# A change to a kernel

A Trainium2 kernel in raw Bass. Each change is traced through the code before it is run; then its result is given, and at the end why.

## The inputs

From the reference program:

~~~python
D_MODEL = 2048
BATCH = 1
SEQ = 256
DEPTH = 2
N_HEADS = 32
HEAD_DIM = 64
SWA_KV_HEADS = 4
SWA_WINDOW = 128
Q_BLOCK = 128
NSA_KV_HEADS = 4
CMP_LEN = 32
CMP_STRIDE = 16
CMP_HIDDEN = 512
SEL_LEN = 64
SEL_TOPK = 16
NSA_WINDOW = 512
D_FF = 5632
CONV_WIDTH = 3
RMS_EPS = 1e-6
MASK_VALUE = -1e30
FORCE_VALUE = 1e30
N_MIXERS = 2
N_SWA_LAYERS = (DEPTH + 1) // 2
N_NSA_LAYERS = DEPTH // 2
SWA_IN = N_HEADS * HEAD_DIM + 2 * SWA_KV_HEADS * HEAD_DIM
NSA_IN = N_HEADS * HEAD_DIM + 6 * NSA_KV_HEADS * HEAD_DIM + 3 * N_HEADS
F32 = jnp.float32
kernel_name = 'hybrid_swa_sink_nsa_convffn'
_drawn_inputs = setup_inputs
def setup_inputs(seed: int = 0) -> dict:
    key = jax.random.key(seed)
    ks = iter(jax.random.split(key, 32))
    def rnd(shape, scale):
        return jax.random.normal(next(ks), shape, jnp.float32) * scale
    HD = N_HEADS * HEAD_DIM
    return {
        'x': rnd((BATCH, SEQ, D_MODEL), 1.0),
        'norm_g': 1.0 + rnd((DEPTH, 4, D_MODEL), 0.02),
        'swa_w_in': rnd((N_SWA_LAYERS, D_MODEL, SWA_IN), D_MODEL ** -0.5),
        'swa_b_in': rnd((N_SWA_LAYERS, SWA_IN), 0.02),
        'swa_sinks': rnd((N_SWA_LAYERS, N_HEADS), 0.5),
        'swa_w_o': rnd((N_SWA_LAYERS, HD, D_MODEL), HD ** -0.5),
        'swa_b_o': rnd((N_SWA_LAYERS, D_MODEL), 0.02),
        'nsa_w_in': rnd((N_NSA_LAYERS, D_MODEL, NSA_IN), D_MODEL ** -0.5),
        'nsa_cmp_pe': rnd((N_NSA_LAYERS, 2, CMP_LEN, HEAD_DIM), 0.1),
        'nsa_cmp_w1': rnd((N_NSA_LAYERS, 2, CMP_LEN * HEAD_DIM, CMP_HIDDEN), (CMP_LEN * HEAD_DIM) ** -0.5),
        'nsa_cmp_b1': rnd((N_NSA_LAYERS, 2, CMP_HIDDEN), 0.02),
        'nsa_cmp_w2': rnd((N_NSA_LAYERS, 2, CMP_HIDDEN, HEAD_DIM), CMP_HIDDEN ** -0.5),
        'nsa_cmp_b2': rnd((N_NSA_LAYERS, 2, HEAD_DIM), 0.02),
        'nsa_w_o': rnd((N_NSA_LAYERS, HD, D_MODEL), HD ** -0.5),
        'ffn_w_gate': rnd((DEPTH, D_MODEL, D_FF), D_MODEL ** -0.5),
        'ffn_w_up': rnd((DEPTH, D_MODEL, D_FF), D_MODEL ** -0.5),
        'ffn_conv_w': rnd((DEPTH, CONV_WIDTH, D_FF), CONV_WIDTH ** -0.5),
        'ffn_conv_b': rnd((DEPTH, D_FF), 0.02),
        'ffn_w_down': rnd((DEPTH, D_FF, D_MODEL), D_FF ** -0.5),
    }
def setup_inputs(seed=0):
    import zlib
    import numpy as np
    out = dict(_drawn_inputs(seed))
    spreads = {}
    factors = {'nsa_cmp_b1': 6.862, 'nsa_cmp_b2': 4.131, 'ffn_conv_b': 3.557}
    for name, (base, spread) in spreads.items():
        noise = np.random.default_rng([zlib.crc32(name.encode()), seed]).standard_normal(out[name].shape)
        drawn = base * np.exp(spread * noise) if base else spread * noise
        out[name] = jnp.asarray(drawn.astype(out[name].dtype))
    for name, factor in factors.items():
        out[name] = (out[name] * factor).astype(out[name].dtype)
    return out
~~~

## The kernel

This version passes the check below. Parts that the changes do not touch are left out, as marked.

~~~python
from contextlib import ExitStack
import numpy as np
import concourse.bass as bass
from concourse import mybir
F32 = mybir.dt.float32
F32R = mybir.dt.float32r
ALU = mybir.AluOpType
ACT = mybir.ActivationFunctionType
P = 128
S = 256
D = 2048
F = 5632
# ... lines 13 to 16 left out
KT = D // P
FT = F // P
UNIT = 512
UT = UNIT // P
NF = F // UNIT
CK = 2
CW = CK * UNIT
RING = 4
CH = KT // CK
CHF = FT // CK
FC = CK * P
# ... lines 28 to 34 left out
TT = S // P
NP = 16
KV0, Q0, O0, FF0, DN0 = 0, 1, 5, 9, 31
KC1, KS1, KW1, WK1, WV1, Q1, O1, FF1, DN1 = 35, 36, 37, 38, 39, 40, 44, 48, 70
# ... lines 39 to 43 left out
TURNED_SUMS = 2
X_BANKS = 3
BLOCKS = 16
LAG = 2
FIRST_SLOT = 3
# ... lines 49 to 58 stand in the diff
CHUNKS = first_chunk(UNITS)
MIXED_AT = first_chunk(KS1)
def used_up(u, c=CH - 1):
    return MIXED_AT + MIXED.index((u, c)) + 1
# ... lines 63 to 66 left out
def halves_before(u):
    without = [b for base in (O0, DN0, O1, DN1) for b in range(base, base + 4)]
# ... lines 69 to 127 left out
def build_program(nc, x, gains, stream, b_in, b_o, sinks, conv, pe, b1, w2, b2k, b2v, w_gates, out):
    with ExitStack() as ctx:
        def sb(name, shape, dt=F32, c=ctx):
            return c.enter_context(nc.sbuf_tensor(name, [P] + shape if isinstance(shape, list) else shape, dt))
        def sem(name):
            return ctx.enter_context(nc.semaphore(name))
        sets = [ctx.enter_context(nc.psum_tensor(f"set{i}", [P, UT, 512], F32)) for i in range(2)]
# ... lines 135 to 137 left out
        norm_banks = [sets[0], sets[1], sets[0], sets[1], sets[1]]
# ... lines 139 to 174 left out
        with ExitStack() as c:
            bo_rows = sb("bo_rows", [D], F32, c)
            gain_rows = sb("gain_rows", [D], F32, c)
# ... lines 178 to 187 left out
        with ExitStack() as c:
            out_f = sb("out_f", [KT, S], F32, c)
        with ExitStack() as c:
# ... lines 191 to 228 left out
            with ExitStack() as c2:
                wg_raw = sb("wg_raw", [KT, 96], F32, c2)
# ... lines 231 to 254 left out
        half_ready, evacuated = sem("half_ready"), sem("evacuated")
        const_in, late_in, filled = sem("const_in"), sem("late_in"), sem("filled")
        gains_in, rows_in, bo_in = sem("gains_in"), sem("rows_in"), sem("bo_in")
        x_in = [sem(f"x_in{c}") for c in range(CH)]
        post_in = sem("post_in")
        rows_turned = sem("rows_turned")
        q_scaled = sem("q_scaled")
# ... lines 262 to 267 stand in the diff
        r_spread, rnorm_ready = sem("r_spread"), sem("rnorm_ready")
        y_first, y_scaled = sem("y_first"), sem("y_scaled")
        y_part_sum, y_part_ready, y_root, y_inverse = sem("y_part_sum"), sem("y_part_ready"), sem("y_root"), sem("y_inverse")
        k_dup_ready, v_turned, v_ready = sem("k_dup_ready"), sem("v_turned"), sem("v_ready")
# ... lines 272 to 293 left out
        out_ready, out_done = sem("out_ready"), sem("out_done")
        diag_part = sem("diag_part")
# ... lines 296 to 300 left out
        def turn_bank(c, kt, t):
            return 2 if c == 0 and kt == 1 else t if c == 0 else c % 2
        def turned_half(n):
            return [norm_banks[n][:, t, t * P:(t + 1) * P] for t in range(TT)]
        def h_before(n):
            return CH * n
# ... lines 307 to 339 left out
        def before_in_set(u):
            for v in range(u - 1, -1, -1):
                if set_of(v) == set_of(u):
                    return v
            return None
        block = ctx.enter_context(nc.Block())
        @block.sync
        def _(sp):
# ... lines 348 to 353 left out
            def x_chunk(c):
                sp.dma_start(xT[:, c * CK:(c + 1) * CK], x[:, c * CK:(c + 1) * CK]).then_inc(x_in[c], 16)
            x_chunk(0)
            for j in range(CK):
                sp.dma_start(raw[:, 0, j * UNIT:(j + 1) * UNIT],
                             stream[0][:, j * UNIT:(j + 1) * UNIT]).then_inc((raw_first, raw_in[0])[j], 16)
            for s in range(1, RING):
                x_chunk(s)
                sp.dma_start(raw[:, s, :], stream[s]).then_inc(raw_in[s], 16)
            for s in range(RING):
                x_chunk(RING + s)
            sp.dma_start(post_sb[:, 0:4], gains.rearrange("p (n two) k -> p n two k", two=2)[:, :, 1]).then_inc(post_in, 16)
            sp.dma_start(post_sb[:, 4], b_o).then_inc(post_in, 16)
            for s in range(RING):
                sp.wait_ge(lo_ready, s + 1)
                sp.dma_start(raw[:, s, :], stream[RING + s]).then_inc(raw_in[s], 16)
            for dst, src in consts:
                sp.dma_start(dst, src).then_inc(const_in, 16)
            turns = stream.rearrange("(n s) p c -> n s p c", s=RING)
            def fetch_run(lo, hi):
                with sp.Fori(0, (hi - lo) // RING) as n:
                    for s in range(RING):
                        sp.wait_ge(lo_ready, n * RING + (lo - RING + s + 1))
                        sp.dma_start(raw[:, s, :], turns[n + lo // RING, s]).then_inc(raw_in[s], 16)
            def fetch_outputs(o):
                for n, (k, c) in enumerate(PAIR_ORDER):
                    g = first_chunk(o) + n
                    sp.wait_ge(lo_ready, g - RING + 1)
                    sp.dma_start(raw[:, g % RING, :], stream[first_chunk(o + k) + c]).then_inc(raw_in[g % RING], 16)
# ... lines 383 to 385 left out
            for n, (u, c) in enumerate(MIXED):
                g = MIXED_AT + n
                sp.wait_ge(lo_ready, g - RING + 1)
                sp.dma_start(raw[:, g % RING, :], stream[first_chunk(u) + c]).then_inc(raw_in[g % RING], 16)
            fetch_run(MIXED_AT + len(MIXED), first_chunk(O1))
            fetch_outputs(O1)
            fetch_run(first_chunk(O1 + 2), CHUNKS)
# ... lines 393 to 399 stand in the diff
            nc.gpsimd.memset(eps[:], EPS).then_inc(filled, 1)
            nc.gpsimd.memset(ident[:], 0.0).then_inc(filled, 1)
            pool.wait_ge(filled, 3)
            nc.gpsimd.affine_select(out=ident[:], in_=ident[:], compare_op=ALU.not_equal, fill=1.0, base=0,
# ... lines 404 to 422 left out
            def bias_tables(layer):
# ... lines 424 to 427 left out
                for i in range(HPG):
                    slope = float(np.exp2(np.float32(-8.0 * (i + 1) / NH)))
                    step(nc.gpsimd.tensor_scalar(bias[:, i, :], dist[:], slope, 1.0, ALU.mult, ALU.mult))
# ... lines 431 to 464 left out
            for layer in range(2):
                if layer == 1:
                    pool.wait_ge(chunk_used, first_chunk(KC1))
# ... lines 468 to 476 left out
                def normalize(m):
# ... lines 478 to 483 left out
                    pool.sem_inc(passed_pool, 1)
                    ends = (0, P, CAUSAL)
                    for h, s in enumerate(pair_heads(layer, m)):
                        i, kind = attention_items(layer)[s]
                        if kind == "swa":
# ... lines 489 to 492 left out
                            nc.gpsimd.tensor_scalar(e[:, P:S], e[:, P:S], recip[:, n, h, 1:2], 1.0, ALU.mult,
                                                    ALU.mult).then_inc(probs_ready, 1)
# ... lines 495 to 507 left out
                def next_bias(m):
# ... lines 509 to 511 left out
                    for h, s in enumerate(pair_heads(layer, m)):
# ... lines 513 to 516 left out
                        pool.sem_inc(passed_pool, 1)
                        t = bias_c[:].rearrange("p a b n -> p (a b n)") if kind == "cmp" else bias[:, i, :]
                        nc.gpsimd.tensor_scalar(t, t, 0.25, 1.0, ALU.mult, ALU.mult).then_inc(bias_ready, 1)
# ... lines 520 to 536 left out
        def _(pe):
            mm = nc.tensor.matmul
            def chunk(c, last_c, g, slot, u, rhs, width, kt0, at, tile_before=None, spread=0, low_ready=0):
                w = width
                for j in range(CK):
# ... lines 542 to 549 left out
                    if first and low_ready:
                        pe.wait_ge(lo_ready, g + 1)
                        for t in range(UT):
                            if t >= CK and set_of(u) == 0:
                                pe.wait_ge(evacuated, UT * (u - 1) + CK * (t - 1))
                            elif at is not None:
                                pe.wait_ge(evacuated, at + t)
# ... lines 557 to 559 left out
                        for t in range(UT):
                            mm(sets[set_of(u)][:, t, w:2 * w], whi[:, slot, t * P:(t + 1) * P], r[:, w:2 * w], start=False,
                               stop=False)
                        continue
                    if u == KV0 and j == 0 and c < last_c:
# ... lines 565 to 572 left out
                        if c == 0:
                            pe.wait_ge(h_ready, 1)
                            pe.wait_ge(lo_ready, 1)
                        continue
                    for t in range(UT + 1):
                        if t < UT:
                            if tile_before and t % CK == 0:
                                tile_before(c * UT + j * CK + t // CK)
                            if c == 0 and j == 0 and at is not None:
                                pe.wait_ge(evacuated, at + t)
# ... lines 583 to 592 left out
                            if t < UT:
                                high(t)
                            if t > 0:
                                last = low(t - 1)
# ... lines 597 to 603 stand in the diff
                    g0 = first_chunk(u) + c
                    if waits:
                        waits(c)
                    chunk(c, n - 1, more_g + g0, g0 % RING, u, lambda kt: source[:, kt, :], width, CK * c, at,
# ... lines 608 to 610 left out
            def token_chunk(u, k, source, c, g, tile_before=None):
# ... lines 612 to 616 left out
                for m, (j, t, i) in enumerate(turns):
                    kt = CK * c + j
                    cols = slice(j * UNIT, (j + 1) * UNIT)
                    if tile_before and m % 3 == 0:
                        tile_before(m // 3)
                    if kt == 0 and i == 0:
                        pe.wait_ge(evacuated, UT * (u if u == O1 else u - 1))
                    if m == 0:
                        pe.wait_ge(lo_ready, g + 1)
                    part = slice(S * (i == 2) + t * P, S * (i == 2) + (t + 1) * P)
                    w = wlo if i == 1 else whi
                    final = kt == CK * n - 1 and i == 2
                    ins = mm(sets[0][:, CK * (k % 2) + t, :], source[:, kt, part], w[:, g % RING, cols],
# ... lines 630 to 644 left out
                                (lambda tile, n=n: before(n * UT + tile)) if n * UT <= LAST_SLOT else None)
            def turn_x(n, c):
                if n == 0:
                    pe.wait_ge(x_in[c], 16)
# ... lines 649 to 655 stand in the diff
                if n == 4 and c >= UT:
                    pe.wait_ge(out_ready, c - UT + 1)
                for kt in range(CK):
                    for t in range(TT):
                        if c == 0 and 1 <= n < 4:
                            if kt == 0 and t == 1:
                                ins.then_inc(x_half_turned, 1)
                                keep_busy(1)
                                pe.wait_ge(x_half, TT * n)
                            if kt == 1 and t == 0:
                                ins.then_inc(x_half_turned, 1)
                                pe.wait_ge(x_ready, CH * (n - 1) + 1)
                        if n == 0:
                            o = norm_banks[n][:, c % X_BANKS, t * S + kt * P:t * S + (kt + 1) * P]
                            src = xT[:, c * CK + kt, t * P:(t + 1) * P]
                        else:
                            o = norm_banks[n][:, c % UT if n == 4 else turn_bank(c, kt, t), kt * S + t * P:kt * S + (t + 1) * P]
                            src = x_sb[:, c, t, kt * P:(kt + 1) * P]
                        ins = nc.tensor.transpose(o, src, ident[:])
                ins.then_inc(x_turned, 1)
            def h_waits(n):
                def waits(c):
                    if n > 0 and c == 0:
                        pe.wait_ge(h_hi_half, n)
# ... lines 680 to 684 left out
                    elif c + 1 < CH:
                        turn_x(n, c + 1)
                    pe.wait_ge(h_ready, h_before(n) + c + 1)
                return waits
# ... lines 689 to 696 stand in the diff
                    mm(sets[1][:, UT - 1, 0:P], ones[:], ident[:], start=True, stop=True)
            def warm_up():
                for _ in range(FIRST_PRODUCTS):
                    mm(sets[1][:, UT - 1, 0:P], ones[:], ones[:], start=True, stop=True)
            def spread_r(n):
                if n == 0:
                    pe.wait_ge(post_in, 32)
                    nc.tensor.transpose(norm_banks[0][0:5 * KT, UT - 1, S:S + P], post_sb[:].rearrange("p a b -> p (a b)"),
                                        ident[:])
                pe.wait_ge(diag_ready, n + 1)
                mm(norm_banks[n][:, UT - 1, 0:S], ones[:], diag[:].rearrange("p a b -> p (a b)"), start=True,
                   stop=True).then_inc(r_spread, 1)
            def q_chunk(u, c, g, banks, tile_before=None):
                slot = g % RING
                for j in range(CK):
                    kt = CK * c + j
                    r = hs[:, kt, :]
                    if kt == KT - 1 or kt == 0 and u > Q1:
# ... lines 715 to 717 left out
                    for n, (t, i) in enumerate(turns):
                        if tile_before and n % 6 == 0:
                            tile_before(c * UT + j * CK + n // 6)
                        if kt == 0 and n == 0:
                            if u in (Q0 + 1, KW1):
                                pe.wait_ge(rnorm_ready, 1 if u < KW1 else 3)
                            if u in (Q0 + 2, Q0 + 3):
                                pe.wait_ge(evacuated, UT * (u - 1))
                            if u in (Q1, Q1 + 1):
                                pe.wait_ge(evacuated, UT * ((KW1 if u == Q1 else KS1) + 1))
                        if kt == 0 and n in (0, 6) and u in (Q1 + 2, Q1 + 3):
                            pe.wait_ge(evacuated, UT * (u - 1) + (2 if n == 0 else 4))
                        if j == 0 and n == 0:
                            pe.wait_ge(lo_ready, g + 1)
                        cols = slice(j * UNIT + t * P, j * UNIT + (t + 1) * P)
# ... lines 733 to 745 left out
            def attention(layer, host):
# ... lines 747 to 752 left out
                def scores(m, n):
# ... lines 754 to 761 left out
                    if kind == "cmp":
                        for p in range(HPG // 2):
                            pe.wait_ge(evacuated, UT * (q0 + g) + p + 1)
# ... lines 765 to 768 left out
                    if kind == "swa":
                        pe.wait_ge(evacuated, UT * (q0 + g) + i // 2 + 1)
# ... lines 771 to 869 left out
            def compress_chunk(u, c, g):
                n = u - WK1
                if c == 0:
                    pe.wait_ge(block_ready, n + 1)
                    pe.wait_ge(pads_ready, n + 1)
                    pe.wait_ge(evacuated, UT * (KC1 + 1))
# ... lines 876 to 890 left out
            def gate_products(c):
                o = sets[1][0:96, 1, :]
                if c == 0:
                    pe.wait_ge(wg_ready, 1)
                    pe.wait_ge(evacuated, UT * (KC1 + 1))
# ... lines 896 to 955 left out
            for layer in range(2):
# ... lines 957 to 964 left out
                else:
                    turn_x(n, 0)
                    unit(KC1, hs, waits=h_waits(n), tile_before=mid_chunk(n), low_ready=n)
# ... lines 968 to 998 left out
            def tail_tiles(c):
                for kt in range(CK):
                    for t in range(TT):
                        yield (t, slice(kt * P, (kt + 1) * P), sets[1][:, c, kt * S + t * P:kt * S + (t + 1) * P])
# ... lines 1003 to 1016 stand in the diff
        def _(act):
            A = nc.scalar.activation
            def split(g0, more=0, turn=0):
                slot = g0 % RING
# ... lines 1021 to 1023 left out
                A(whi[:, slot, :], raw[:, slot, :], ACT.Copy).then_inc(hi_ready, 1)
            def loop_terms(lp):
                return (lp[0] * lp[1], lp[0] * (lp[1] // RING * 16), lp[0] * lp[2]) if lp else (0, 0, 0)
            def unit_first_half(u, lp=None, bias_of=None, scale=1.0, width=S, by_tile=False):
# ... lines 1028 to 1030 left out
                if bias_of is None:
                    if scale == 1.0 and not by_tile:
                        A(half[:, st, :, 0:width], sets[st][:, :, 0:width], ACT.Copy).then_inc(half_ready, UT)
                    else:
                        for t in range(UT):
                            A(half[:, st, t, :], sets[st][:, t, 0:S], ACT.Copy, scale=scale).then_inc(half_ready, 1)
                else:
                    for t in range(UT):
                        A(half[:, st, t, :], sets[st][:, t, 0:S], ACT.Identity, bias=bias_of(t),
                          scale=scale).then_inc(half_ready, 1)
            def unit(u, evac, lp=None, done=RING, after_split=None, norm_next=False):
                more, turn, _ = loop_terms(lp)
                n = CHF if (DN0 <= u < DN0 + 4 or u >= DN1) else CH
# ... lines 1044 to 1052 left out
            def load_sqrt():
                A(spare[:], eps[:], ACT.Sqrt)
            def take_root(k):
                act.wait_ge(total_sq, k + 1)
                A(root[:], sq_total[:], ACT.Sqrt, bias=eps[:], scale=1.0 / D).then_inc(root_ready, 1)
            def square_x(n, q):
                if n > 0:
                    act.wait_ge(x_ready, CH * (n - 1) + CK * (q + 1))
                else:
                    act.wait_ge(x_copied, CK * (q + 1))
                for t in range(TT):
                    if q > 0:
                        act.wait_ge(x_squared, 8 * n + 2 * (q - 1) + t + 1)
                    elif n > 0:
# ... lines 1067 to 1072 stand in the diff
                for kt in range(CK):
                    if c == 0 and kt == 0:
# ... lines 1075 to 1080 stand in the diff
                    ins = A(hs[:, c * CK + kt, 0:S], norm_banks[n][:, turn_bank(c, kt, 0), kt * S:(kt + 1) * S], ACT.Copy,
                            scale=g_sb[:, gain, c * CK + kt:c * CK + kt + 1])
                ins.then_inc(h_hi_ready, 1)
            def high_of_x(c):
                act.wait_ge(x_in[c], 16)
                for kt in range(CK):
                    k = c * CK + kt
                    ins = A(hs[:, k, 0:S], xT[:, k, :], ACT.Copy, scale=g_sb[:, 0, k:k + 1])
# ... lines 1089 to 1091 left out
            def bias_kv(which):
                act.wait_ge(summed, which + 1)
                t = (k_raw, v_raw)[which]
                for f in range(2):
                    b = 16 + 2 * which + f
                    A(t[:, 0, f, :], t[:, 0, f, :], ACT.Identity, bias=b_in_sb[:, b:b + 1]).then_inc(kv_biased, 1)
            def split_first():
                for j in range(CK):
                    act.wait_ge((raw_first, raw_in[0])[j], 16)
                    A(whi[:, 0, j * UNIT:(j + 1) * UNIT], raw[:, 0, j * UNIT:(j + 1) * UNIT],
                      ACT.Copy).then_inc((hi_first, hi_ready)[j], 1)
# ... lines 1103 to 1137 left out
            def y_evac(u, n, k):
                biased = O0 <= u < O0 + 4
                def evac():
                    for t in range(TT):
                        act.wait_ge(y_first if t == 0 else chunk_used, 4 * n + k + 1 if t == 0 else end_of(u))
                        src = sets[0][:, CK * (k % 2) + t, :]
                        if biased:
                            act.wait_ge(evacuated, UT * u + CK * (t + 1))
# ... lines 1146 to 1151 left out
                        A(dst, src, ACT.Square, accum_out=sq_y[:, t, k:k + 1]).then_inc(y_squared, 1)
# ... lines 1153 to 1158 left out
            def attention(layer, host):
# ... lines 1160 to 1163 left out
                def copy_turned(m, h):
                    act.wait_ge(probs_turned, item(layer, m, h) + 1)
                    if pair_item(layer, m)[1] == "cmp":
# ... lines 1167 to 1169 left out
                        A(turned_c[:, 0, :], ps_turned[:, 0:S], ACT.Copy).then_inc(turned_copied, 1)
# ... lines 1171 to 1177 left out
                    A(turned[:, n, h, 0:wide], ps_turned[:, 0:wide], ACT.Copy).then_inc(turned_copied, 1)
                def copy_scores(m):
                    g = group_pair(layer, m)[0]
                    act.wait_ge(cmp_scored, g + 1)
                    A(scored_c[:], ps_scores[0][1][:, 0:S], ACT.Copy).then_inc(cmp_copied, 1)
                def exponents(m, h):
                    g, n = group_pair(layer, m)
                    i, kind = attention_items(layer)[attention_pairs(layer)[n][h]]
                    if kind == "cmp":
                        act.wait_ge(cmp_step, g * 6 + 3)
                        A(probs_c[:], probs_c[:], ACT.Exp, scale=-1.0).then_inc(exp_ready, 1)
# ... lines 1189 to 1200 left out
                def pair_high(m):
# ... lines 1202 to 1204 left out
                    A(os_[:, g * 4 + p, 0:S], ps_o[:, 0:S], ACT.Copy).then_inc(o_hi_ready, 1)
                def twin_high(m):
                    act.wait_ge(o_ready, items_through(layer, m + 1))
                    A(os_[:, m:m + 2, 0:S], ps_o[:].rearrange("p (a s) -> p a s", a=2), ACT.Copy).then_inc(o_hi_ready, 2)
# ... lines 1209 to 1251 left out
            for layer in range(2):
# ... lines 1253 to 1264 left out
                def block_high(n):
                    act.wait_ge(block_built, n + 1)
                    A(blocks[n][:, :, 0, 0:GROUPS * NC], block_f[:], ACT.Copy).then_inc(block_hi, 1)
                def gate_weights_high():
                    act.wait_ge(late_in, 64)
                    A(wg_split[:, :, 0, :], wg_raw[:], ACT.Copy).then_inc(wg_hi, 1)
                def copy_z(n):
# ... lines 1272 to 1276 left out
                    A(z_sb[:], sets[1][:, 3 * n, :], ACT.Copy).then_inc(z_ready, 1)
                def copy_gates():
                    act.wait_ge(gate_dot, 1)
                    A(gate_t[0:96, :], sets[1][0:96, 1, 0:S], ACT.Copy).then_inc(gate_half, 1)
# ... lines 1281 to 1288 left out
                def copy_values():
                    for w in range(2):
                        act.wait_ge(v_turned, 2 + w)
                        A(v_nat[:, w].rearrange("p a b -> p (a b)"), sets[1][:, 1 - w, :], ACT.Copy).then_inc(v_ready, 1)
                def after_values():
                    if layer == 0:
                        act.wait_ge(v_turned, 1)
                        A(v_nat[:, 0].rearrange("p a b -> p (a b)"), sets[1][:, 0, :], ACT.Copy).then_inc(v_ready, 1)
# ... lines 1297 to 1309 left out
                    A(vc_all[0:GROUPS * NC, :], ps_o[0:GROUPS * NC, 0:HD], ACT.Copy).then_inc(vc_ready, 1)
                def q_bias(u):
                    if layer == 1:
                        return
                    for t in range(UT):
                        act.wait_ge(prepared, 2)
                        act.wait_ge(q_scaled, UT * (u - Q0) + t + 1)
                        A(qg[:, t, :], qg[:, t, :], ACT.Identity,
                          bias=b_q[:, UT * (u - Q0) + t:UT * (u - Q0) + t + 1]).then_inc(evacuated, 1)
                def copy_repeated():
                    act.wait_ge(vc_rep_done, 1)
                    A(vc_rep[:, 0, :], sets[1][:, 0, 0:GROUPS * HD], ACT.Copy).then_inc(vc_rep_hi, 1)
# ... lines 1322 to 1350 left out
                else:
                    unit(q0, lambda: q_bias(q0), after_split=after_split)
                    act.wait_ge(rows_turned, 1)
                    act.dma_start(rows.rearrange("n (k f) -> (n k) f", f=P), post_rows[0:5 * KT, :]).then_inc(rows_made, 16)
# ... lines 1355 to 1359 left out
                act.dma_start(gain_rows[:], rows[n].partition_broadcast(P)).then_inc(rows_in, 16)
# ... lines 1361 to 1367 left out
                def ffn_pair(ff, lp, f, first=False):
# ... lines 1369 to 1374 left out
                    A(gate[:], gate[:], ACT.Silu).then_inc(gate_ready, 1)
# ... lines 1376 to 1380 left out
                    A(hid[:, bass.ds(f * UT, UT), 0:S], gate[:], ACT.Copy).then_inc(hid_hi, 1)
# ... lines 1382 to 1384 left out
                act.wait_ge(chunk_used, first_chunk(dn))
                act.dma_start(gain_rows[:], rows[n + 1].partition_broadcast(P)).then_inc(rows_in, 16)
                load_sqrt()
                for k in range(4):
# ... lines 1389 to 1398 stand in the diff
            def split(g0, more=0):
                slot = g0 % RING
                dve.wait_ge(hi_ready, more + (g0 + 1))
                V.tensor_tensor(wlo[:, slot, :], raw[:, slot, :], whi[:, slot, :].bitcast(F32),
# ... lines 1403 to 1405 left out
            def unit(u, evac, lp=None, done=RING, after_split=None, norm_next=False):
                more, _ = loop_terms(lp)
                n = CHF if (DN0 <= u < DN0 + 4 or u >= DN1) else CH
# ... lines 1409 to 1417 left out
            def add_halves(u, dst, lp=None, scale=None, width=S):
                _, more_e = loop_terms(lp)
                st = set_of(u)
                for t in range(UT):
                    dve.wait_ge(half_ready, more_e + (halves_before(u) + t + 1))
                    b, h = sets[st][:, t, width:2 * width], half[:, st, t, 0:width]
                    if scale is None:
                        ins = V.tensor_tensor(dst(t), h, b, ALU.add)
                    else:
                        ins = V.scalar_tensor_tensor(dst(t), b, scale, h, ALU.mult, ALU.add)
                    ins.then_inc(evacuated, 1)
# ... lines 1429 to 1438 left out
            def part_of_y(n):
                V.tensor_reduce(y_part[:], sq_y[:, :, 0:3], mybir.AxisListType.X, ALU.add).then_inc(y_part_sum, 1)
                dve.wait_ge(y_part_sum, n + 1)
                V.tensor_scalar(y_part[:], y_part[:], 1.0 / D, EPS, ALU.mult, ALU.add).then_inc(y_part_ready, 1)
# ... lines 1443 to 1446 left out
            def low_of_h(n, gain, c):
                dve.wait_ge(*((h_hi_half, n) if c == 0 else (h_hi_ready, h_before(n) + c + 1)))
                for kt in range(CK):
                    if c == 0 and kt == 1:
                        ins.then_inc(h_half, 1)
                        dve.wait_ge(h_hi_ready, h_before(n) + 1)
                    k = c * CK + kt
                    if k == 0:
                        for t, src in enumerate(turned_half(n)):
                            at_t = slice(t * P, (t + 1) * P)
                            ins = V.scalar_tensor_tensor(hs[:, 0, S:2 * S][:, at_t], src, g_sb[:, gain, 0:1],
                                                         hs[:, 0, at_t].bitcast(F32), ALU.mult, ALU.subtract)
                        continue
                    ins = V.scalar_tensor_tensor(hs[:, k, S:2 * S], norm_banks[n][:, turn_bank(c, kt, 0), kt * S:(kt + 1) * S],
                                                 g_sb[:, gain, k:k + 1], hs[:, k, 0:S].bitcast(F32),
                                                 ALU.mult, ALU.subtract)
                ins.then_inc(h_ready, 1)
# ... lines 1464 to 1467 left out
            def low_of_x(c):
# ... lines 1469 to 1475 left out
                ins.then_inc(h_ready, 1)
            def copy_x(c):
                dve.wait_ge(x_turned, c + 1)
                V.tensor_copy(x_sb[:, c].rearrange("p t f -> p (t f)"), norm_banks[0][:, c % X_BANKS, :]).then_inc(x_copied, 1)
# ... lines 1480 to 1504 left out
            def after_q0_split(c):
# ... lines 1506 to 1511 left out
                if c == RING + 3:
                    dve.wait_ge(const_in, 16 * N_CONST)
                    V.tensor_scalar(b_q[:], b_in_sb[:, 0:16], -HD ** -0.5, None, ALU.mult).then_inc(prepared, 1)
                    V.tensor_scalar(neg_sinks[:], sinks_sb[:], -1.0, None, ALU.mult).then_inc(prepared, 1)
# ... lines 1516 to 1523 left out
            def scale_y(u, n, k, t):
                cols = slice(k * UNIT, (k + 1) * UNIT)
                gain = gain_rows[:, cols].rearrange("p (a f) -> p a f", a=CK)
                part = y[:, CK * k:CK * (k + 1), t, :]
                dve.wait_ge(y_squared, 8 * n + 2 * k + t + 1)
                if O0 <= u < O0 + 4:
                    V.tensor_tensor(part, part, gain, ALU.mult).then_inc(y_scaled, 1)
                    return
                V.tensor_tensor(part, sets[0][:, CK * (k % 2) + t, :].rearrange("p (a f) -> p a f", a=CK), gain,
                                ALU.mult).then_inc(evacuated, CK)
            def y_evac(u, n, k):
                def evac():
# ... lines 1536 to 1539 left out
                    if O0 <= u < O0 + 4:
                        bias_row = bo_rows[:, k * UNIT:(k + 1) * UNIT].rearrange("p (a f) -> p a f", a=CK)
                        for t in range(TT):
                            dve.wait_ge(y_first if t == 0 else chunk_used, 4 * n + k + 1 if t == 0 else end_of(u))
                            V.tensor_tensor(y[:, CK * k:CK * (k + 1), t, :],
                                            sets[0][:, CK * (k % 2) + t, :].rearrange("p (a f) -> p a f", a=CK), bias_row,
                                            ALU.add).then_inc(evacuated, CK)
# ... lines 1547 to 1551 left out
            def add_y(lo, hi, done, by, f=slice(0, FC)):
                for t in range(TT):
                    ins = V.scalar_tensor_tensor(x_sb[:, lo:hi, t, f], y[:, lo:hi, t, f], r_token[:, t:t + 1],
                                                 x_sb[:, lo:hi, t, f], ALU.mult, ALU.add)
                ins.then_inc(done, by)
            def norms(n, u_last, gain, u=None):
                if n == 0:
                    dve.wait_ge(y_scaled, 7)
# ... lines 1560 to 1565 stand in the diff
                    else:
                        dve.wait_ge(evacuated, UT * (u_last + 1))
                if u is None:
                    for t in range(TT):
                        inverse_of_y(n, t)
                        V.tensor_scalar(diag[:, t, :], ident[:], r_token[:, t:t + 1], None, ALU.mult).then_inc(diag_part, 1)
                        ins = V.scalar_tensor_tensor(x_sb[:, 2, t, :], y[:, 2, t, :], r_token[:, t:t + 1], x_sb[:, 2, t, :],
                                                     ALU.mult, ALU.add)
                    ins.then_inc(x_ready, 1)
                    for c in range(3, CH):
# ... lines 1576 to 1581 stand in the diff
                    inverse_of_y(n, t)
# ... lines 1583 to 1598 stand in the diff
                split(g0 + 6)
                low_of_h(n + 1, gain, 5)
                split(g0 + 7)
                token_sum(sq_x, x_squared, 8 * (n + 2))
                low_of_h(n + 1, gain, 6)
                token_inverse(n + 1)
                make_diag()
                low_of_h(n + 1, gain, 7)
            def spread_to_rnorm(n):
                dve.wait_ge(r_spread, n + 1)
                if n == 0:
                    V.tensor_copy(post_rows[0:5 * KT, :], norm_banks[0][0:5 * KT, UT - 1, S:S + P]).then_inc(rows_turned, 1)
                V.tensor_copy(rnorm[:], norm_banks[n][:, UT - 1, 0:S]).then_inc(rnorm_ready, 1)
                dve.wait_ge(rnorm_ready, n + 1)
            def times_r(u, t, k):
                dve.wait_ge(evacuated, UT * (u + 1))
                V.tensor_tensor(t, t, row_of_r(t.shape[1]), ALU.mult).then_inc(summed, 1)
                dve.wait_ge(summed, k)
            def attention(layer, host):
# ... lines 1618 to 1621 left out
                def add_bias(m, h):
# ... lines 1623 to 1641 left out
                    dve.sem_inc(passed_dve, 1)
# ... lines 1643 to 1650 left out
                def reciprocals(m):
# ... lines 1652 to 1654 left out
                    if kind == "cmp":
# ... lines 1656 to 1662 left out
                        V.tensor_tensor(sum_c[:], sum_c[:], gates_c, ALU.mult).then_inc(cmp_step, 1)
                        dve.wait_ge(cmp_step, g * 6 + 6)
                        V.tensor_tensor(probs_c[:], probs_c[:], sum_c[:].unsqueeze(3).to_broadcast([P, TT, HPG, NP]),
                                        ALU.mult).then_inc(cmp_probs, 1)
# ... lines 1667 to 1761 left out
            for layer in range(2):
# ... lines 1763 to 1780 left out
                def read_kv(n):
                    dve.wait_ge(chunk_used, used_up((KS1, KW1)[n]))
                    for k, t in enumerate((k_raw, v_raw)):
                        V.tensor_tensor(t[:, n], sets[0][:, 2 * n + k, :].rearrange("p (f s) -> p f s", f=2), row_of_r(2),
                                        ALU.mult).then_inc(evacuated, 2)
                    dve.wait_ge(evacuated, UT * ((KS1, KW1)[n] + 1))
                    dve.sem_inc(summed, 1)
                def sum_gates():
                    dve.wait_ge(gate_half, 1)
                    V.tensor_tensor(gate_t[0:96, :], gate_t[0:96, :], sets[1][0:96, 1, S:2 * S], ALU.add).then_inc(gate_summed, 1)
                    dve.wait_ge(gate_summed, 1)
                    V.tensor_tensor(gate_t[0:96, :], gate_t[0:96, :], rnorm[0:96, :], ALU.mult).then_inc(gate_scaled, 1)
# ... lines 1793 to 1801 left out
                def q_evac(u, halves=(0, 1)):
                    g = u - q0
                    for half_unit in halves:
# ... lines 1805 to 1812 left out
                        V.scalar_tensor_tensor(qg[:, 2 * half_unit:2 * half_unit + 2, :],
                                               bank.rearrange("p (t s) -> p t s", t=2), -HD ** -0.5, row_of_r(2),
                                               ALU.mult, ALU.mult).then_inc(evacuated if layer == 1 else q_scaled, 2)
# ... lines 1816 to 1948 left out
~~~

## The check

Each version is built for the chip and then run in the instruction-level simulator with its race detector on. The run must end, and the outputs must be finite and agree with the reference within bounds. A version can fail by a data race, a semaphore race, a deadlock, NaN or inf, wrong values, a read of memory that it has not written, or a refusal by the build. The simulator fills memory that was never written with NaN and refuses most reads of bytes that still belong to an earlier tile.

## Change 1, to the kernel above

~~~diff
--- before.py
+++ after.py
@@ -49,10 +49,10 @@
 COMPRESSED, COMPRESSED_TURNED = -1, -2
 LAST_SLOT = 47
 PAIR_ORDER = [(0, c) for c in range(5)] + [(1, 0), (0, 5)] + [(1, c) for c in range(1, 6)] + [(0, 6), (0, 7), (1, 6), (1, 7)]
-IDLE_PRODUCTS = (4, 3)
+IDLE_PRODUCTS = (4, 3, 9)
 BLOCK_SPLITS = (8, 10, 12, 14)
 FIRST_PRODUCTS = 10
-OUT_PARTS = [(0, 4, 2), (4, 8, 4), (8, 12, 6), (12, 14, 7), (14, 15, 8), (15, 16, 9)]
+OUT_PARTS = [(0, 4, 2), (4, 8, 4), (8, 12, 6), (12, 14, 7), (14, 15, 8)]
 def first_chunk(u):
     longer = min(max(u - DN0, 0), 4) + min(max(u - DN1, 0), 4)
     return CH * u + (CHF - CH) * longer
@@ -262,6 +262,7 @@
         rows_made, x_copied, kv_biased = sem("rows_made"), sem("x_copied"), sem("kv_biased")
         prepared = sem("prepared")
         x_half, x_half_turned, h_hi_half, h_half = sem("x_half"), sem("x_half_turned"), sem("h_hi_half"), sem("h_half")
+        last_copied, last_y_copied, last_scaled = sem("last_copied"), sem("last_y_copied"), sem("last_scaled")
         x_ready, x_turned, h_hi_ready, h_ready = sem("x_ready"), sem("x_turned"), sem("h_hi_ready"), sem("h_ready")
         x_squared, y_squared, total_sq = sem("x_squared"), sem("y_squared"), sem("total_sq")
         root_ready, r_ready, diag_ready = sem("root_ready"), sem("r_ready"), sem("diag_ready")
@@ -393,7 +394,9 @@
             for lo, hi, copies in OUT_PARTS:
                 sp.wait_ge(out_ready, copies)
                 sp.dma_start(out[:, lo:hi], out_f[:, lo:hi]).then_inc(out_done, 16)
-            sp.wait_ge(out_done, 16 * len(OUT_PARTS))
+            sp.wait_ge(last_copied, 1)
+            sp.dma_start(out[:, KT - 1:KT], out_f[:, KT - 1:KT]).then_inc(out_done, 16)
+            sp.wait_ge(out_done, 16 * (len(OUT_PARTS) + 1))
         @block.gpsimd
         def _(pool):
             nc.gpsimd.memset(ones[:], 1.0).then_inc(filled, 1)
@@ -597,7 +600,7 @@
                 last.then_inc(chunk_used, 1)
             def unit(u, source, lp=None, width=S, waits=None, tile_before=None, after_chunk=None, spread=0, low_ready=0):
                 n = CH
-                v = before_in_set(u)
+                v = DN0 - 1 if u == KC1 else before_in_set(u)
                 more_g, more_e = (lp[0] * lp[1], lp[0] * lp[2]) if lp else (0, 0)
                 at = None if v is None else more_e + (UT * v + 1)
                 for c in range(n):
@@ -649,7 +652,7 @@
                     if c >= X_BANKS:
                         pe.wait_ge(x_copied, c - X_BANKS + 1)
                 elif n < 4 and c == 0:
-                    keep_busy(0)
+                    keep_busy(0 if n > 1 else 2)
                     pe.wait_ge(x_half, TT * (n - 1) + 1)
                 else:
                     pe.wait_ge(x_ready, CH * (n - 1) + c + 1 - (TURNED_SUMS if n == 4 else 0))
@@ -689,8 +692,9 @@
             def mid_chunk(n):
                 def before(tile):
                     if tile == CK:
+                        pe.wait_ge(h_ready, h_before(n) + 1)
+                    if tile == CK + 1:
                         turn_x(n, 1)
-                        pe.wait_ge(h_ready, h_before(n) + 1)
                 return before
             def keep_busy(k):
                 for _ in range(IDLE_PRODUCTS[k]):
@@ -1003,14 +1007,13 @@
             for c in range(TURNED_SUMS):
                 for n, (t, f, o) in enumerate(tail_tiles(c)):
                     mm(o, x_sb[:, c, t, f], ident[:], start=n == 0, stop=False)
-            for half_of in range(TT):
-                pe.wait_ge(diag_part, half_of + 1)
-                for c in range(TURNED_SUMS):
+            for c in range(TURNED_SUMS):
+                for half_of in range(TT):
+                    pe.wait_ge(diag_part, half_of + 1)
                     for n, (t, f, o) in enumerate(tail_tiles(c)):
                         if t == half_of:
                             ins = mm(o, y[:, c, t, f], diag[:, t, :], start=False, stop=n == CK * TT - 1)
-                    if half_of == TT - 1:
-                        ins.then_inc(x_turned, 1)
+                ins.then_inc(x_turned, 1)
             for c in range(TURNED_SUMS, CH):
                 turn_x(4, c)
         @block.scalar
@@ -1067,6 +1070,11 @@
                         act.wait_ge(y_squared, 8 * n - 1 + t)
                     A(unread[:, t, :].rearrange("p (a f) -> p a f", a=CK), x_sb[:, q * CK:(q + 1) * CK, t, :], ACT.Square,
                       accum_out=sq_x[:, t, q:q + 1]).then_inc(x_squared, 1)
+            def copy_last_y(n):
+                A(y[:, 3 * CK:4 * CK, 1, :], sets[0][:, CK + 1, :].rearrange("p (a f) -> p a f", a=CK),
+                  ACT.Copy).then_inc(last_y_copied, 1)
+                act.wait_ge(last_y_copied, 1)
+                act.sem_inc(evacuated, CK)
             def high_of_h(n, gain, c):
                 if c > 0:
                     act.wait_ge(x_turned, CH * n + c + 1)
@@ -1075,6 +1083,8 @@
                         for t, src in enumerate(turned_half(n)):
                             act.wait_ge(x_half_turned, TT * (n - 1) + t + 1)
                             ins = A(hs[:, 0, t * P:(t + 1) * P], src, ACT.Copy, scale=g_sb[:, gain, 0:1])
+                            if t == 0 and n == 3:
+                                copy_last_y(n - 1)
                         ins.then_inc(h_hi_half, 1)
                         act.wait_ge(x_turned, CH * n + 1)
                         continue
@@ -1389,10 +1399,10 @@
                     unit(dn + k, y_evac(dn + k, n + 1, k), norm_next=k == 3)
             for c in range(CH):
                 act.wait_ge(x_turned, CH * 4 + c + 1)
-                for part in [slice(0, CK)] if c < CH - 1 else [slice(0, 1), slice(1, 2)]:
-                    A(out_f[:, c * CK + part.start:c * CK + part.stop, :],
-                      norm_banks[4][:, c % UT, part.start * S:part.stop * S].rearrange("p (a s) -> p a s", s=S),
-                      ACT.Copy).then_inc(out_ready, 1)
+                part = slice(0, CK if c < CH - 1 else 1)
+                A(out_f[:, c * CK:c * CK + part.stop, :],
+                  norm_banks[4][:, c % UT, 0:part.stop * S].rearrange("p (a s) -> p a s", s=S),
+                  ACT.Copy).then_inc(out_ready, 1)
         @block.vector
         def _(dve):
             V = nc.vector
@@ -1560,6 +1570,13 @@
                 else:
                     dve.wait_ge(evacuated, UT * u_last + CK)
                 def last_y():
+                    if n == 2:
+                        part = y[:, 3 * CK:4 * CK, 1, :]
+                        gain_part = gain_rows[:, 3 * UNIT:4 * UNIT].rearrange("p (a f) -> p a f", a=CK)
+                        dve.wait_ge(last_y_copied, 1)
+                        V.tensor_tensor(part, part, gain_part, ALU.mult).then_inc(last_scaled, 1)
+                        dve.wait_ge(last_scaled, 1)
+                        return
                     scale_y(u_last, n, 3, 1)
                     if n == 0:
                         dve.wait_ge(y_scaled, 8)
@@ -1576,6 +1593,8 @@
                         add_y(c, c + 1, x_ready, 1)
                         if c == 4:
                             last_y()
+                    dve.wait_ge(x_turned, CH * 5)
+                    V.tensor_copy(out_f[:, KT - 1, :], norm_banks[4][:, (CH - 1) % UT, S:2 * S]).then_inc(last_copied, 1)
                     return
                 g0 = first_chunk(u)
                 for t in range(TT):
@@ -1583,16 +1602,17 @@
                     V.scalar_tensor_tensor(x_sb[:, 0, t, 0:P], y[:, 0, t, 0:P], r_token[:, t:t + 1], x_sb[:, 0, t, 0:P],
                                            ALU.mult, ALU.add).then_inc(x_half, 1)
                 add_y(0, 1, x_ready, 1, slice(P, FC))
-                last_y()
                 low_of_h(n + 1, gain, 0)
                 add_y(1, 2, x_ready, 1)
-                add_y(2, 4, x_ready, 2)
+                add_y(2, 3, x_ready, 1)
                 low_of_h(n + 1, gain, 1)
+                last_y()
+                add_y(3, 4, x_ready, 1)
+                low_of_h(n + 1, gain, 2)
                 split(g0 + 3)
-                low_of_h(n + 1, gain, 2)
                 add_y(4, 6, x_ready, 2)
+                low_of_h(n + 1, gain, 3)
                 split(g0 + 4)
-                low_of_h(n + 1, gain, 3)
                 add_y(6, 8, x_ready, 2)
                 split(g0 + 5)
                 low_of_h(n + 1, gain, 4)
~~~

### Trace

1. Hunks in order.
 - `IDLE_PRODUCTS` gains 9. `OUT_PARTS` loses `(15,16,9)`.
 - Three new semaphores: `last_copied`, `last_y_copied`, `last_scaled`.
 - SP sends column 15 after `last_copied`.
 - `unit` takes `v = DN0 - 1` for KC1.
 - `turn_x` uses `keep_busy(2)` for n=1.
 - `mid_chunk` waits for `h_ready` at tile 2 and turns chunk 1 at tile 3.
 - The tail's `c` and `half_of` loops swap (sets[1] banks 0 and 1).
 - ACT gains `copy_last_y` (sets[0] bank 3 to `y[:, 6:8, 1]`), called in `high_of_h` at n=3.
 - ACT's last output copy covers only kt 0.
 - DVE's `last_y` has an n=2 branch. The final `norms` copies sets[1] bank 3, columns 256 to 511, into `out_f[:, 15]`.
 - `norms` reorders `last_y`, the adds, the splits and `low_of_h`.

2. Output counts. ACT increments `out_ready` once for each of c=0..7, so the total is 8. The parts wait for 2, 4, 6, 7 and 8. Part (14,15,8) needs column 14, which c=7 writes as its kt 0. Column 15 is gated by `last_copied`. There are 5+1 DMAs and the wait is 16*6. `turn_x(4,7)` waits for `out_ready` 4, from c=0..3. The counts close.

3. `keep_busy(2)` writes the same sets[1] bank 3 columns 0:128 as the four products did, at the same place on PE. Only the number changes.

4. KC1's bank wait. Does it still protect its set? `at = UT*30+1 = 121`, so t=3 waits for 124, which is every tile of unit 30. The DN0 sums go through `sets[0]` in `token_chunk`, and `norm_banks[2]` is sets[0] while KC1 runs. `set_of` is left out, but compress and gate code writing `sets[1]` after `UT*(KC1+1)` agrees with KC1 in sets[1]. The last earlier contents of sets[1] that another engine reads are FF0's, evacuated by 124. The new value also avoids waiting on DN0+3's last increments, which `last_y` now gives later.

5. `last_y` for n=1 reads sets[0] bank 3. Can PE overwrite it first? `turn_bank` gives banks 0, 1 and 2 for c=0 and c%2 afterwards. Bank 3 is touched by `spread_r`, after `diag_ready`, and `make_diag()` follows far later in DVE order. Closed.

6. `mid_chunk`. In chunk 0 the first j takes the low-ready path and `continue`. j=1 gives tile 2 at t=0 and tile 3 at t=2. Tile 2 waits for `h_ready` 1 from `low_of_h(0)`, which needs `x_turned` CH*n+1, given by `turn_x(n,0)` before the unit. Tile 3 needs `x_ready` 2, from `add_y(1,2)` right after `low_of_h(0)`. Bank 1, rewritten by c=1, was read in `low_of_h(0)`. There is no cycle.

7. DVE reorder, with `x_ready` counts inside one norm. `add_y(2,3)` gives 3 before low 1, and PE's `turn_x(2)` in `h_waits(1)` needs 3. `last_y`, then `add_y(3,4)`, gives 4 before low 2; `turn_x(3)` needs 4. `add_y(4,6)` precedes low 3, and `turn_x(4)` needs 5. `add_y(6,8)` precedes low 4, and `turn_x(6)` and `turn_x(7)` need 7 and 8. `split(g0+3)` follows low 2, whose turn happens after chunk 0. `split(g0+4)` follows low 3, whose turn happens after chunk 1. PE needs these splits at chunks 3 and 4. ACT's interleaving of `square_x(1)`, which needs `x_ready` 4, is left out, so nothing is claimed against it.

8. The n=2 `last_y`. ACT has waited for the sums in `y_evac` and squared bank 3 before `high_of_h(3, ..., 0)`. It copies to `y[:, 6:8, 1]`, waits for `last_y_copied` 1, then increments `evacuated` by 2. DVE waits for the same count, multiplies by the gain and waits for `last_scaled` before `add_y(6,8)` reads the part. The read after write is fenced both times.

9. Could `evacuated` be met by a wrong increment? DVE's two for t=0 precede `x_half`, which precedes `x_half_turned`, which ACT waits on. ACT's two precede the second half's activation and `h_hi_half`, on which DVE waits before reaching FF1's evacuation. PE's FF1 low path waits for `UT*(u-1)+4` at t=3, for exactly this bank, and DVE's `last_y` is no longer needed for it. That matters because `low_of_h(1)` now comes before `last_y`: without ACT's increment, PE would wait for it in a cycle. For FF0 the biased evacuation gives the counts earlier. Closed.

10. Tail loops. For c=0, halves 0 and 1 are added, with `diag_part` 1 then 2. The last matmul of half 1 is n=3, with stop true, and `x_turned` follows. c=1 repeats this with its waits already met. The start flag occurs once per bank, in the earlier `x_sb` loop, so no partial sum's bits are cleared. `x_turned` still reaches 40.

11. The last output copy. Which bytes do the two engines touch, and what orders them? ACT at c=7 does `act.wait_ge(x_turned, CH * 4 + c + 1)`, which is 40, then reads `norm_banks[4][:, c % UT, 0:part.stop * S]`: sets[1] bank 3, columns 0 to 255. DVE does `dve.wait_ge(x_turned, CH * 5)`, also 40, then reads `norm_banks[4][:, (CH - 1) % UT, S:2 * S]`: sets[1] bank 3, columns 256 to 511. Both cover all 128 partitions, hence the same four quadrants. The columns are right, since kt=1 lies at S, and the written SBUF columns 14 and 15 are disjoint.

12. Is some other wait between them? DVE does not wait for `out_ready`, and ACT does not wait for `last_copied`. One PE increment releases both. ACT may still be finishing c=6, but that does not hold back DVE, and 256 elements take each engine long enough to overlap. The Trainium skill's PSUM page says ACT and DVE on one bank and quadrant collide even when both read and at disjoint columns, raise `PSUM_COLLISION`, and may return wrong data. The earlier code put both parts on ACT, so the queue separated them.

13. Does printed code overlap ACT and DVE reads of one bank elsewhere? `add_halves` waits for `half_ready`, `sum_gates` for `gate_half`, and `low_of_h` for `h_hi_ready` or `h_hi_half`. Unbiased `scale_y` waits for `y_squared` although its operands do not need ACT's result. At c=0, kt 1 sits in bank 2, apart from the kt 0 banks. These printed pairs are serialised, so they give no evidence that an unordered pair is accepted.

14. DVE's gain read in `last_y` at c=4 is earlier on DVE and precedes the turns PE must finish before 40. SP's DMA follows `last_copied`. No fault there.

15. Weighing. The counts, the moved `last_y` and KC1's wait hold on the printed lines. The only fault is the unordered ACT and DVE read of sets[1] bank 3 at the end, a bank conflict that both engines' equal waits permit. Whether the detector reports a conflict between two reads is the uncertainty; if it does not, the values are right and the version passes. The forecast is a PSUM bank conflict at the last output copy.

Verdict before the run: it fails with a data race (chance of passing: 42 in 100).

### Result

The version failed with a data race.

~~~text
PsumBankConflict: PSUM bank conflict (core 0): Activation READ(set1) and the earlier DVE READ(set1) both use PSUM bank 7, partitions 0-31, and nothing orders them: the earlier instruction is DVE instruction #2038 and engine Activation is only synchronized with DVE instructions through #2037.
Prior Instruction I-14635 : DVE TensorCopy wait:S[x_turned]>=40 out=[dt.float32@out_f_set+3840:[[4096, 128], [1, 256]]] in=[dt.float32@set1_set+1792:[[2048, 128], [1, 256]]]  update:S[last_copied]++1
Current Instruction I-12158 : ACT Activation wait:S[x_turned]>=40 out=[dt.float32@out_f_set+3584:[[4096, 128], [1, 256]]] in=[dt.float32@set1_set+1536:[[2048, 128], [1, 256]], 0, 1, 0] func=ActivationFunctionType.Copy  update:S[out_ready]++1
~~~

## Trying a fix

Steps 11 and 12 found it: at `x_turned` 40, DVE instruction #2038 reads set1 from 1792 and Activation from 1536, both in PSUM bank 7. A repair can part the banks; sets[0] bank 0 for column 15 keeps the two copies independent, unlike a wait.

~~~diff
--- before.py
+++ after.py
@@ -674,4 +674,6 @@
                         else:
                             o = norm_banks[n][:, c % UT if n == 4 else turn_bank(c, kt, t), kt * S + t * P:kt * S + (t + 1) * P]
+                            if n == 4 and c == CH - 1 and kt == 1:
+                                o = sets[0][:, 0, S + t * P:S + (t + 1) * P]
                             src = x_sb[:, c, t, kt * P:(kt + 1) * P]
                         ins = nc.tensor.transpose(o, src, ident[:])
@@ -1595,5 +1597,5 @@
                             last_y()
                     dve.wait_ge(x_turned, CH * 5)
-                    V.tensor_copy(out_f[:, KT - 1, :], norm_banks[4][:, (CH - 1) % UT, S:2 * S]).then_inc(last_copied, 1)
+                    V.tensor_copy(out_f[:, KT - 1, :], sets[0][:, 0, S:2 * S]).then_inc(last_copied, 1)
                     return
                 g0 = first_chunk(u)
~~~

ACT now reads set1 bank 3 and DVE reads set0 bank 0, after the same 40th `x_turned`. Bank 0 last held the third down unit's sums; DVE's scaling waits for ACT's squares, and PE's last transposes wait for the later final `x_ready`, so both readers are done. No count changes. The remaining risk is a left-out reader of that bank or a fault after the old stopping point, which looks small. Chance of passing: 88 in 100.

The patched version passed the check.

The pass confirms that separate banks end the reported conflict, and that no later fault was hidden behind it; the patched version was not run on a chip. The patch cures the fault without a new wait: both copies still start from the fortieth `x_turned`, so their overlap and the whole change stay. It gives up only the reuse of one bank for the last chunk. The printed code shows no second place to mend.

## Why change 1 failed

The deciding rule comes from the message and the Trainium skill's page on PSUM alike: accesses by two engines to one bank and quadrant must be ordered, reads at disjoint columns included. Before the change ACT copied both parts, in queue order.

A chip would be harmed whenever the reads overlap: the page measured the error (status 1004) and mostly wrong data for this pairing. This kernel on a chip: not run.

The trace in hindsight. The forecast was right, and steps 11 and 12 decided it. Step 4 infers the set of KC1 with `set_of` left out, step 6 relies on the left-out definition of `first`, and step 7 leaves ACT's interleaving open; the result does not test these directly, though the patched version keeps those changes and passes. Step 15's doubt, whether a conflict between two reads is reported, is settled by the message: it is.

To carry over. When part of a PSUM evacuation moves from one engine to another, compare the banks and quadrants that both read, and find a wait between them, or give each its own bank or its own quadrant; disjoint columns and a shared producer's semaphore do not order the two reads.
